# Decode attention over paged K and V: regrouping of the two page parts per ring half, the score matmuls and the value matmuls

A Trainium2 kernel in raw Bass, reviewed for correctness before it was run.

## The reference

~~~python
import math
import jax, jax.numpy as jnp
from jax import lax
import numpy as np
D_MODEL = 1024
BATCH = 1
SEQ = 1024
DEPTH = 1
DEC_BATCH = 8
DEC_SEQ = 1
PAST_LEN = 8192
PAGE_SIZE = 128
D_MIX = D_MODEL
ATTN_WIDTH = D_MIX // 2
S5_WIDTH = D_MIX - ATTN_WIDTH
HEAD_DIM = 64
V_DIM = 2 * HEAD_DIM
N_HEADS = ATTN_WIDTH // V_DIM
ROT_DIM = HEAD_DIM // 4
ROPE_THETA = 500000.0
Q_BLOCK = 128
S5_GROUP = 16
S5_GROUPS = S5_WIDTH // S5_GROUP
S5_STATE = 64
N_GROUPS_MOE = 4
EXP_PER_GROUP = 8
N_EXPERTS = N_GROUPS_MOE * EXP_PER_GROUP
TOP_K_IN_GROUP = 2
D_EXPERT = D_MODEL // 4
PROJ_COLS = 2 * N_HEADS * HEAD_DIM * 2 + N_HEADS * V_DIM + S5_WIDTH
EPS = 1e-5
NEG_INF = -1e30
kernel_name = "hymba_diffattn_s5_hmoe_step"
def rmsnorm(x, g):
    xf = x.astype(jnp.float32)
    y = xf * lax.rsqrt(jnp.mean(xf * xf, axis=-1, keepdims=True) + EPS)
    return (y * g.astype(jnp.float32)).astype(x.dtype)
def rope_partial(x, pos):
    inv = ROPE_THETA ** (-jnp.arange(0, ROT_DIM, 2, dtype=jnp.float32) / ROT_DIM)
    ang = pos.astype(jnp.float32)[:, None] * inv[None, :]
    cos = jnp.cos(ang)[None, :, None, :]
    sin = jnp.sin(ang)[None, :, None, :]
    xf = x.astype(jnp.float32)
    x1 = xf[..., :ROT_DIM // 2]
    x2 = xf[..., ROT_DIM // 2:ROT_DIM]
    out = jnp.concatenate([x1 * cos - x2 * sin, x2 * cos + x1 * sin, xf[..., ROT_DIM:]], axis=-1)
    return out.astype(x.dtype)
def diff_attend(q, k, v, q_pos, k_pos, lam, subln_g, lambda_init):
    s = jnp.einsum('bqhcd,bkhcd->bhcqk', q, k).astype(jnp.float32)
    mask = k_pos[None, :] <= q_pos[:, None]
    s = jnp.where(mask, s, NEG_INF)
    p = jax.nn.softmax(s, axis=-1)
    a = p[:, :, 0] - lam * p[:, :, 1]
    o = jnp.einsum('bhqk,bkhe->bqhe', a, v.astype(jnp.float32))
    o = o * lax.rsqrt(jnp.mean(o * o, axis=-1, keepdims=True) + EPS)
    o = o * subln_g.astype(jnp.float32) * (1.0 - lambda_init)
    return o.astype(v.dtype)
def s5_mix(u, h0_re, h0_im, a_re, a_im, log_dt, b_re, b_im, c_re, c_im, d_skip, w_glu, b_glu):
    nb, ns, _ = u.shape
    uf = u.astype(jnp.float32).reshape(nb, ns, S5_GROUPS, S5_GROUP)
    lam = lax.complex(a_re.astype(jnp.float32), a_im.astype(jnp.float32))
    dt = jnp.exp(log_dt.astype(jnp.float32))[:, None]
    lam_bar = jnp.exp(lam * dt)
    b_c = lax.complex(b_re.astype(jnp.float32), b_im.astype(jnp.float32))
    b_bar = ((lam_bar - 1.0) / lam)[:, :, None] * b_c
    bu = jnp.einsum('gph,bsgh->bsgp', b_bar, uf.astype(jnp.complex64))
    a = jnp.broadcast_to(lam_bar, bu.shape)
    def combine(e1, e2):
        a1, x1 = e1
        a2, x2 = e2
        return a1 * a2, a2 * x1 + x2
    a_cum, h = lax.associative_scan(combine, (a, bu), axis=1)
    h0 = lax.complex(h0_re.astype(jnp.float32), h0_im.astype(jnp.float32))
    h = h + a_cum * h0[:, None]
    c_c = lax.complex(c_re.astype(jnp.float32), c_im.astype(jnp.float32))
    y = jnp.real(jnp.einsum('ghp,bsgp->bsgh', c_c, h))
    y = y + d_skip.astype(jnp.float32).reshape(S5_GROUPS, S5_GROUP) * uf
    y = jax.nn.gelu(y.reshape(nb, ns, S5_WIDTH))
    y = y * jax.nn.sigmoid(y @ w_glu.astype(jnp.float32) + b_glu.astype(jnp.float32))
    h_last = h[:, -1]
    return y.astype(u.dtype), jnp.real(h_last), jnp.imag(h_last)
def hier_moe(h, w_rg, b_rg, w_re, b_re, w_gate, w_up, w_down):
    nb, ns, dm = h.shape
    t = h.reshape(-1, dm)
    gl = (t @ w_rg + b_rg).astype(jnp.float32)
    gp = jax.nn.softmax(gl, axis=-1)
    g_idx = jnp.argmax(gl, axis=-1)
    g_w = jnp.take_along_axis(gp, g_idx[:, None], axis=1)
    el = (jnp.einsum('td,gde->tge', t, w_re) + b_re).astype(jnp.float32)
    el = jnp.take_along_axis(el, g_idx[:, None, None], axis=1)[:, 0]
    ep = jax.nn.softmax(el, axis=-1)
    w2, i2 = lax.top_k(ep, TOP_K_IN_GROUP)
    w2 = w2 / jnp.sum(w2, axis=-1, keepdims=True)
    gid = g_idx[:, None] * EXP_PER_GROUP + i2
    comb = jnp.sum(jax.nn.one_hot(gid, N_EXPERTS, dtype=jnp.float32) * (g_w * w2)[..., None], axis=1)
    out = jnp.zeros(t.shape, jnp.float32)
    for e in range(N_EXPERTS):
        he = jax.nn.silu(t @ w_gate[e]) * (t @ w_up[e])
        out = out + comb[:, e:e + 1] * (he @ w_down[e]).astype(jnp.float32)
    return out.astype(h.dtype).reshape(nb, ns, dm)
def decoder_layer(x, pos, past_k, past_v, h0_re, h0_im, lambda_init,
                  ln1_g, w_in, lambda_q1, lambda_k1, lambda_q2, lambda_k2, subln_g,
                  s5_a_re, s5_a_im, s5_log_dt, s5_b_re, s5_b_im, s5_c_re, s5_c_im, s5_d, w_glu, b_glu,
                  w_out, ln2_g, w_router_group, b_router_group, w_router_expert, b_router_expert,
                  w_gate, w_up, w_down):
    nb, ns, _ = x.shape
    hn = rmsnorm(x, ln1_g)
    proj = hn @ w_in
    qk_w = 2 * N_HEADS * HEAD_DIM
    q = proj[..., :qk_w]
    k = proj[..., qk_w:2 * qk_w]
    v = proj[..., 2 * qk_w:2 * qk_w + N_HEADS * V_DIM].reshape(nb, ns, N_HEADS, V_DIM)
    u = proj[..., 2 * qk_w + N_HEADS * V_DIM:]
    q = rope_partial(q.reshape(nb, ns, 2 * N_HEADS, HEAD_DIM), pos) * (HEAD_DIM ** -0.5)
    k = rope_partial(k.reshape(nb, ns, 2 * N_HEADS, HEAD_DIM), pos)
    lam = (jnp.exp(jnp.sum(lambda_q1.astype(jnp.float32) * lambda_k1.astype(jnp.float32)))
           - jnp.exp(jnp.sum(lambda_q2.astype(jnp.float32) * lambda_k2.astype(jnp.float32)))
           + lambda_init)
    q5 = q.reshape(nb, ns, N_HEADS, 2, HEAD_DIM)
    if past_k is None:
        k5 = k.reshape(nb, ns, N_HEADS, 2, HEAD_DIM)
        n_blk = ns // Q_BLOCK
        qb = q5.reshape(nb, n_blk, Q_BLOCK, N_HEADS, 2, HEAD_DIM).transpose(1, 0, 2, 3, 4, 5)
        pb = pos.reshape(n_blk, Q_BLOCK)
        ob = lax.map(lambda qp: diff_attend(qp[0], k5, v, qp[1], pos, lam, subln_g, lambda_init), (qb, pb))
        attn = ob.transpose(1, 0, 2, 3, 4).reshape(nb, ns, ATTN_WIDTH)
    else:
        k_all = jnp.concatenate([past_k, k], axis=1).reshape(nb, -1, N_HEADS, 2, HEAD_DIM)
        v_all = jnp.concatenate([past_v, v], axis=1)
        k_pos = jnp.arange(k_all.shape[1], dtype=jnp.int32)
        attn = diff_attend(q5, k_all, v_all, pos, k_pos, lam, subln_g, lambda_init).reshape(nb, ns, ATTN_WIDTH)
    s5_out, h_re, h_im = s5_mix(u, h0_re, h0_im, s5_a_re, s5_a_im, s5_log_dt, s5_b_re, s5_b_im,
                                s5_c_re, s5_c_im, s5_d, w_glu, b_glu)
    x = x + jnp.concatenate([attn, s5_out], axis=-1) @ w_out
    x = x + hier_moe(rmsnorm(x, ln2_g), w_router_group, b_router_group, w_router_expert,
                     b_router_expert, w_gate, w_up, w_down)
    return x, k, v, h_re, h_im
def setup_inputs(seed: int = 0) -> dict:
    key = jax.random.key(seed)
    ks = jax.random.split(key, 40)
    f32 = jnp.float32
    n_pages = PAST_LEN // PAGE_SIZE
    n_pool = (DEC_BATCH * n_pages * 5) // 4
    def nrm(k, shape, scale):
        return jax.random.normal(k, shape, f32) * scale
    x_prompt = nrm(ks[0], (BATCH, SEQ, D_MODEL), 1.0)
    x_sample = nrm(ks[1], (DEC_BATCH, DEC_SEQ, D_MODEL), 1.0)
    cache_k = nrm(ks[2], (DEPTH, n_pool, PAGE_SIZE, 2 * N_HEADS, HEAD_DIM), 1.0)
    cache_v = nrm(ks[3], (DEPTH, n_pool, PAGE_SIZE, N_HEADS, V_DIM), 1.0)
    state_s5_re = nrm(ks[4], (DEPTH, DEC_BATCH, S5_GROUPS, S5_STATE), 0.5)
    state_s5_im = nrm(ks[5], (DEPTH, DEC_BATCH, S5_GROUPS, S5_STATE), 0.5)
    page_table = jax.random.permutation(ks[6], n_pool)[:DEC_BATCH * n_pages].reshape(DEC_BATCH, n_pages).astype(jnp.int32)
    ln1_g = 1.0 + nrm(ks[7], (DEPTH, D_MODEL), 0.01)
    w_in = nrm(ks[8], (DEPTH, D_MODEL, PROJ_COLS), D_MODEL ** -0.5)
    lambda_q1 = nrm(ks[9], (DEPTH, HEAD_DIM), 0.1)
    lambda_k1 = nrm(ks[10], (DEPTH, HEAD_DIM), 0.1)
    lambda_q2 = nrm(ks[11], (DEPTH, HEAD_DIM), 0.1)
    lambda_k2 = nrm(ks[12], (DEPTH, HEAD_DIM), 0.1)
    subln_g = 1.0 + nrm(ks[13], (DEPTH, V_DIM), 0.01)
    s5_a_re = -0.5 + nrm(ks[14], (DEPTH, S5_GROUPS, S5_STATE), 0.01)
    s5_a_im = math.pi * jnp.arange(S5_STATE, dtype=f32)[None, None, :] + nrm(ks[15], (DEPTH, S5_GROUPS, S5_STATE), 0.01)
    s5_log_dt = jax.random.uniform(ks[16], (DEPTH, S5_GROUPS), f32, minval=math.log(1e-3), maxval=math.log(1e-1))
    s5_b_re = nrm(ks[17], (DEPTH, S5_GROUPS, S5_STATE, S5_GROUP), (2 * S5_GROUP) ** -0.5)
    s5_b_im = nrm(ks[18], (DEPTH, S5_GROUPS, S5_STATE, S5_GROUP), (2 * S5_GROUP) ** -0.5)
    s5_c_re = nrm(ks[19], (DEPTH, S5_GROUPS, S5_GROUP, S5_STATE), S5_STATE ** -0.5)
    s5_c_im = nrm(ks[20], (DEPTH, S5_GROUPS, S5_GROUP, S5_STATE), S5_STATE ** -0.5)
    s5_d = nrm(ks[21], (DEPTH, S5_WIDTH), 0.5)
    w_glu = nrm(ks[22], (DEPTH, S5_WIDTH, S5_WIDTH), S5_WIDTH ** -0.5)
    b_glu = nrm(ks[23], (DEPTH, S5_WIDTH), 0.01)
    w_out = nrm(ks[24], (DEPTH, D_MIX, D_MODEL), D_MIX ** -0.5)
    ln2_g = 1.0 + nrm(ks[25], (DEPTH, D_MODEL), 0.01)
    w_router_group = nrm(ks[26], (DEPTH, D_MODEL, N_GROUPS_MOE), D_MODEL ** -0.5)
    b_router_group = nrm(ks[27], (DEPTH, N_GROUPS_MOE), 0.01)
    w_router_expert = nrm(ks[28], (DEPTH, N_GROUPS_MOE, D_MODEL, EXP_PER_GROUP), D_MODEL ** -0.5)
    b_router_expert = nrm(ks[29], (DEPTH, N_GROUPS_MOE, EXP_PER_GROUP), 0.01)
    w_gate = nrm(ks[30], (DEPTH, N_EXPERTS, D_MODEL, D_EXPERT), D_MODEL ** -0.5)
    w_up = nrm(ks[31], (DEPTH, N_EXPERTS, D_MODEL, D_EXPERT), D_MODEL ** -0.5)
    w_down = nrm(ks[32], (DEPTH, N_EXPERTS, D_EXPERT, D_MODEL), D_EXPERT ** -0.5)
    ln_f_g = 1.0 + nrm(ks[33], (D_MODEL,), 0.01)
    return {"x_prompt": x_prompt, "x_sample": x_sample, "cache_k": cache_k, "cache_v": cache_v,
            "state_s5_re": state_s5_re, "state_s5_im": state_s5_im, "page_table": page_table,
            "ln1_g": ln1_g, "w_in": w_in, "lambda_q1": lambda_q1, "lambda_k1": lambda_k1,
            "lambda_q2": lambda_q2, "lambda_k2": lambda_k2, "subln_g": subln_g,
            "s5_a_re": s5_a_re, "s5_a_im": s5_a_im, "s5_log_dt": s5_log_dt,
            "s5_b_re": s5_b_re, "s5_b_im": s5_b_im, "s5_c_re": s5_c_re, "s5_c_im": s5_c_im,
            "s5_d": s5_d, "w_glu": w_glu, "b_glu": b_glu, "w_out": w_out, "ln2_g": ln2_g,
            "w_router_group": w_router_group, "b_router_group": b_router_group,
            "w_router_expert": w_router_expert, "b_router_expert": b_router_expert,
            "w_gate": w_gate, "w_up": w_up, "w_down": w_down, "ln_f_g": ln_f_g}
def reference(x_prompt, x_sample, cache_k, cache_v, state_s5_re, state_s5_im, page_table,
              ln1_g, w_in, lambda_q1, lambda_k1, lambda_q2, lambda_k2, subln_g,
              s5_a_re, s5_a_im, s5_log_dt, s5_b_re, s5_b_im, s5_c_re, s5_c_im, s5_d, w_glu, b_glu,
              w_out, ln2_g, w_router_group, b_router_group, w_router_expert, b_router_expert,
              w_gate, w_up, w_down, ln_f_g):
    n_prompt, seq, _ = x_prompt.shape
    n_dec, dec_seq, _ = x_sample.shape
    past_len = page_table.shape[1] * cache_k.shape[2]
    pos_p = jnp.arange(seq, dtype=jnp.int32)
    pos_s = past_len + jnp.arange(dec_seq, dtype=jnp.int32)
    zeros_state = jnp.zeros((n_prompt, S5_GROUPS, S5_STATE), jnp.float32)
    xp, xs = x_prompt, x_sample
    kp_l, vp_l, hrp_l, hip_l, ks_l, vs_l, hrs_l, his_l = [], [], [], [], [], [], [], []
    for l in range(DEPTH):
        lambda_init = 0.8 - 0.6 * math.exp(-0.3 * l)
        lw = (ln1_g[l], w_in[l], lambda_q1[l], lambda_k1[l], lambda_q2[l], lambda_k2[l], subln_g[l],
              s5_a_re[l], s5_a_im[l], s5_log_dt[l], s5_b_re[l], s5_b_im[l], s5_c_re[l], s5_c_im[l],
              s5_d[l], w_glu[l], b_glu[l], w_out[l], ln2_g[l], w_router_group[l], b_router_group[l],
              w_router_expert[l], b_router_expert[l], w_gate[l], w_up[l], w_down[l])
        xp, kp, vp, hrp, hip = decoder_layer(xp, pos_p, None, None, zeros_state, zeros_state, lambda_init, *lw)
        past_k = cache_k[l, page_table].reshape(n_dec, past_len, 2 * N_HEADS, HEAD_DIM)
        past_v = cache_v[l, page_table].reshape(n_dec, past_len, N_HEADS, V_DIM)
        xs, ksn, vsn, hrs, his = decoder_layer(xs, pos_s, past_k, past_v, state_s5_re[l], state_s5_im[l],
                                               lambda_init, *lw)
        kp_l.append(kp); vp_l.append(vp); hrp_l.append(hrp); hip_l.append(hip)
        ks_l.append(ksn); vs_l.append(vsn); hrs_l.append(hrs); his_l.append(his)
    y_prompt = rmsnorm(xp, ln_f_g)
    y_sample = rmsnorm(xs, ln_f_g)
    new_k_prompt = jnp.stack(kp_l, axis=0)
    new_v_prompt = jnp.stack(vp_l, axis=0)
    new_s5_re_prompt = jnp.stack(hrp_l, axis=0)
    new_s5_im_prompt = jnp.stack(hip_l, axis=0)
    new_k_sample = jnp.stack(ks_l, axis=0)
    new_v_sample = jnp.stack(vs_l, axis=0)
    new_s5_re_sample = jnp.stack(hrs_l, axis=0)
    new_s5_im_sample = jnp.stack(his_l, axis=0)
    return (y_prompt, y_sample, new_k_prompt, new_v_prompt, new_s5_re_prompt, new_s5_im_prompt,
            new_k_sample, new_v_sample, new_s5_re_sample, new_s5_im_sample)
_drawn_inputs = setup_inputs
def setup_inputs(seed=0):
    import zlib
    import numpy as np
    out = dict(_drawn_inputs(seed))
    spreads = {}
    factors = {'ln1_g': 3.607,
     'lambda_q1': 3.7,
     'lambda_k1': 8.0,
     'subln_g': 4.483,
     's5_a_re': 3.954,
     'b_glu': 8.0,
     'ln2_g': 2.881,
     'b_router_group': 4.38,
     'b_router_expert': 3.676,
     'ln_f_g': 5.685}
    for name, (base, spread) in spreads.items():
        noise = np.random.default_rng([zlib.crc32(name.encode()), seed]).standard_normal(out[name].shape)
        drawn = base * np.exp(spread * noise) if base else spread * noise
        out[name] = __import__('jax').numpy.asarray(drawn.astype(out[name].dtype))
    for name, factor in factors.items():
        out[name] = (out[name] * factor).astype(out[name].dtype)
    return out
~~~

## The kernel before

This version passed the check below.

Parts that the change does not touch are left out, as marked.

~~~python
import numpy as np
import concourse.bass as bass
from concourse import mybir
from contextlib import ExitStack
SEQ, NB, D = 1024, 8, 1024
TT = SEQ + NB
KD = D // 128
NT = SEQ // 128
H, HD, VD = 4, 64, 128
QKW = 2 * H * HD
PROJ = 4 * QKW
NPAGE, PG = 64, 128
POOL = NB * NPAGE * 5 // 4
RING = 16
GRP = 8
TURNS = NPAGE // RING
SPP = 4
NPASS = NB // SPP
UPB = NPAGE // GRP
NROT = 8
G5, W5, P5 = 32, 16, 64
NP5 = G5 // 2
NQ = 4
GQ, JQ = G5 // NQ, NP5 // NQ
CH = 8
NC = SEQ // CH
UC, HC = NC + 2 * NB, NC + 2 * NB + 1
NE, EG, NG = 32, 8, 4
DE = D // 4
CAP = 128 - NB
MAXT = 52
EPS = 1e-5
NEG = -1e30
LINIT = 0.8 - 0.6
MAGIC = 12582912.0
GELU_C = float(np.sqrt(2.0 / np.pi))
C_ID, C_ONE, C_UP, C_MASK = 0, 128, 256, 384
C_SUM = 512
C_NEG = 640
C_M0, C_M1 = 656, 672
C_I8, C_I32, C_THR, C_TOK, C_VAL, C_TI = 688, 696, 728, 737, 746, 755
C_NH = C_TI + 128
C_END = C_NH + 1
BANKS = 6
HALVES = ("u", "k", "v", "q", "out")
PAGE_US, PAGE_LAG, PACE = 6.0, 3.6, 7.1
QP = 4
PARTS = GRP // QP
def psum_keys(unit):
    k, a = unit[0], unit[1:]
    first = len(a) > 1 and a[-1] == 0
    return {
        "stats": [(("ss",), 2)], "dqkv": [(("dp",), 1)], "dprep": [(("rep",), 2), (("dqt",), 1)],
# ... lines 54 to 68 left out
def streams():
    dec = []
    for x in range(NPASS):
        for t in range(TURNS):
            for g in range(2):
                for y in range(SPP):
# ... lines 75 to 77 left out
        for y in range(SPP):
            b = SPP * x + y
            for t in range(TURNS):
                for g in range(2):
                    late = [(("pt", x), 1.2)] if t + g + y == 0 else [(dec[-2][0], 1.2)] if t + g == 0 else []
                    dec.append((("V", x, y, t, g), 1.95, late))
                    if t + g == 0 and y:
                        dec[-1], dec[-2] = dec[-2], dec[-1]
            dec.append((("ov", b), 0.4, [(("V", x, y, TURNS - 1, 1), 1.5)]))
    dec += [(("dout",), 0.1, [(("ov", NB - 1), 1.0)]), (("dout2",), 0.2, [(("dout",), 2.0)]),
            (("out", NT), 4.0, [(("dout2",), 1.0), (("out", NT - 1, 1, 1), 0.0)]), (("hn", NT), 0.0, [(("out", NT), 2.0)]),
            (("hs", NT), 0.0, [(("hn", NT), 2.5)]), (("hT", NT), 1.0, [(("hs", NT), 0.8)]),
            (("r", NT), 1.1, [(("hT", NT), 0.6), (("r", NT - 1), 0.0)])]
    half = 3.56
    proj = []
    for n in range(4):
        for a in range(2):
            proj += [(("u", n, a, f), half, []) for f in range(2)]
    for i in range(NT):
        proj += [(("k", i, f), half, []) for f in range(2)]
        if i:
            proj.append((("kt", i - 1), 0.6, [(("k", i - 1, 1), 3.5)]))
    proj.append((("v", 0, 0), half, []))
    proj.append((("kt", NT - 1), 0.6, [(("k", NT - 1, 1), 3.5)]))
    proj.append((("v", 0, 1), half, []))
    for i in range(1, NT):
        proj += [(("v", i, f), half, []) for f in range(2)]
    qs = []
    for i in range(NT):
        x = [(("qt", i - 2), 1.5)] if i >= 2 else [(("v", NT - 1, 1), 0)]
        qs += [(("q", i, 0), half, x), (("q", i, 1), half, [])]
    qt = [(("qt", i), 0.6, [(("q", i, 1), 3.5)] + ([(("S", i - 1, H - 1), 0)] if i else [])) for i in range(NT)]
    S, C, T, O = [], [], [], []
    heads = [(i, h) for i in range(NT) for h in range(H)]
    for n, (i, h) in enumerate(heads):
        w = 0.128 * (i + 1)
        x = [(("qt", i), 1.5)] + ([(("O",) + heads[n - 2], 0)] if n >= 2 else [])
# ... lines 115 to 117 left out
        x = [(("T", i, h), 0.5 + 0.8 * w)]
        if h == 0 and i:
            x.append((("ot", i - 1), 0))
        O.append((("O", i, h), 0.2 + 0.37 * (i + 1), x))
# ... lines 122 to 135 left out
    for n in range(4):
        late += [(("glu", n, a), half, [(("ld1",), 14.0)]) for a in range(2)]
    late += [(("glu", 4, 0), 2.0, [])]
    late += [(("ld3",), 0.0, [(("O", NT - 1, H - 1), 0.1)])]
    fin = []
    for i in range(NT):
        x = [(("ld3",), 9.0), (("glu", 4, 0), 2.5), (("ot", NT - 1), 1.0)]
        late += [(("out", i, a, f), half, x) for a in range(2) for f in range(2)]
        fin += [(("hn", i), 0.0, [(("out", i, 1, 1), 1.2)]), (("hs", i), 0.0, [(("hn", i), 2.8)]),
                (("hT", i), 1.0, [(("hs", i), 1.0)]), (("r", i), 0.7, [(("hT", i), 1.7)])]
# ... lines 146 to 155 left out
def make_plan():
# ... lines 157 to 162 left out
    def place(unit):
        p, spots = nxt, []
        for key, n in psum_keys(unit):
            if n == 2 and p % 2:
                p = (p + 1) % BANKS
            spots.append((p, n))
            p = (p + n) % BANKS
        return p, spots
    while True:
        heads = []
        for rank, k in enumerate(lists):
            if at[k] < len(lists[k]):
                unit, cost, after = lists[k][at[k]]
# ... lines 176 to 190 left out
        for p, n in spots:
            for b in range(p, p + n):
                free[b] = t + hold(unit)
                later = ("bG",) + unit[1:] if unit[0] == "bY" else unit[:-1] + (1,) if unit[0] in HALVES and len(unit) > 2 else None
                if later:
                    free[b] = never
# ... lines 197 to 206 left out
def banks(plan):
    spot, held, count, p = {}, [None] * BANKS, [0] * BANKS, 0
    for unit in plan:
        for key, n in psum_keys(unit):
            if n == 2 and p % 2:
                p = (p + 1) % BANKS
            count[p] += 1
# ... lines 214 to 218 left out
def hymba_step(nc, io):
    f32, i32, u32 = mybir.dt.float32, mybir.dt.int32, mybir.dt.uint32
    ALU, ACT, AX = mybir.AluOpType, mybir.ActivationFunctionType, mybir.AxisListType.X
    MUL, ADD, SUB, MAX, MIN = ALU.mult, ALU.add, ALU.subtract, ALU.max, ALU.min
    PLAN = [u + x for u in make_plan() for x in ([(p,) for p in range(PARTS)] if u[0] in ("K", "V") else [()])]
    SPOT, USES = banks(PLAN)
    POW = {}
    for unit in PLAN:
        if unit[0] in ("stats", "dout", "hn") or (unit[0] == "O" and unit[2] == H - 1):
            POW[unit] = len(POW)
    ctx = ExitStack()
    with ctx:
        def sb(name, shape, dt=f32):
            return ctx.enter_context(nc.sbuf_tensor(name, shape, dt))
        def sem(name):
            return ctx.enter_context(nc.semaphore(name))
# ... lines 235 to 242 left out
        xm = sb("xm", [128, KD, TT])
        ring = sb("ring", [128, RING, 512])
        dv = sb("dv", [NB, QKW])
        qpad = sb("qpad", [128, H, NB, 32])
        knT = sb("knT", [128, H, NB])
        sall = sb("sall", [128, TURNS, 512])
        snew = sb("snew", [128, NB])
        ptn = sb("ptn", [NB, 128])
# ... lines 251 to 270 left out
        V = region(4096, NT * QKW, "p (t n) -> p t n", t=NT)
# ... lines 272 to 275 left out
        P = region(13312, 4096, "p (s c n) -> p s c n", s=2, c=2)
# ... lines 277 to 287 left out
        AB = [region(19584 + 512 * m, 512) for m in range(2)]
        PB = region(20608, 1024, "p (m j r h) -> p m j r h", m=2, j=JQ, r=CH)
        E = region(20608, 1024, "p (m j c) -> p m j c", m=2, j=JQ)
        T5 = region(21632, 1024, "p (g q) -> p g q", g=GQ)
        U = region(22656, GQ * UC, "p (g c) -> p g c", g=GQ)
# ... lines 293 to 325 left out
        R = [region(b, SEQ, "p (t n) -> p t n", t=NT) for b in (21504, 22528)]
        TO = [region(b, NT * MAXT, "p (t n) -> p t n", t=NT) for b in (23552, 23968)]
        OH = [region(24384 + 256 * c, 256, "p (t e) -> p t e", t=NT) for c in range(2)]
        OHs = region(24896, 288, "p (t e) -> p t e", t=NT + 1)
        xmf, ringf = xm[:, :, :].rearrange("p k n -> p (k n)"), ring[:, :, :].rearrange("p a n -> p (a n)")
        WX = [region(21504, 6144), ringf[:, 0:6144], region(9216, 6144), xmf[:, 0:6144]]
        Wgu = [w[:, 0:4096].rearrange("p (k n) -> p k n", k=KD) for w in WX]
        Wdn = [w[:, 4096:6144].rearrange("p (k n) -> p k n", k=2) for w in WX]
        hg = [qpad[:, :, :, :].rearrange("p h b n -> p (h b n)"), ringf[:, 6144:7168]]
        hgT = [x.rearrange("p (k n) -> p k n", k=KD) for x in (region(28280, 1024), xmf[:, 6144:7168])]
        yb = [region(15360 + 1024 * s, 1024) for s in range(2)]
# ... lines 337 to 340 left out
        SC = ctx.enter_context(nc.psum_tensor("SC", [128, 512], f32))
        OD = ctx.enter_context(nc.psum_tensor("OD", [128, 512], f32))
        nkP, mxT, mbP, lP, aP = OD[0:32, 0:NB], OD[0:1, 128:256], OD[:, 256:257], OD[:, 257:258], OD[:, 260:264]
        WA = ctx.enter_context(nc.psum_tensor("WA", [128, 512 * BANKS], f32))
        W = [WA[:, 1024 * i:1024 * i + 1024] for i in range(3)]
# ... lines 346 to 349 left out
        s_xk = [sem(f"s_xk{k}") for k in range(KD)]
        s_pg = [sem(f"s_pg{k}") for k in range(RING // QP)]
        s_pgfree = sem("s_pgfree")
        s_tab = sem("s_tab")
        s_sq, s_sqread, s_xg, s_rstd, s_rep = sem("s_sq"), sem("s_sqread"), sem("s_xg"), sem("s_rstd"), sem("s_rep")
# ... lines 355 to 373 left out
        s_xo, s_sq2, s_h2, s_h2T = (sem(x) for x in (
            "s_xo", "s_sq2", "s_h2", "s_h2T"))
        s_hst = [sem(f"s_hst{n}") for n in range(2)]
        s_fx = sem("s_fx")
        s_rexp, s_rex2, s_oh, s_lst, s_route = (sem(x) for x in ("s_rexp", "s_rex2", "s_oh", "s_lst", "s_route"))
        m_w = [sem(f"m_w{n}") for n in range(4)]
        m_hg = [sem(f"m_hg{n}") for n in range(2)]
        m_st = [sem(f"m_st{n}") for n in range(2)]
        m_sd = [sem(f"m_sd{n}") for n in range(2)]
        m_T, m_hT, m_gu, m_th, m_he, m_heT, m_heS, m_y, m_ys = (sem(x) for x in (
            "m_T", "m_hT", "m_gu", "m_th", "m_he", "m_heT", "m_heS", "m_y", "m_ys"))
        s_stored = sem("s_stored")
        s_row, s_col = sem("s_row"), sem("s_col")
        f_g = s_xk + [sem("f_gd")]
        f_gf, f_x, f_sq, f_ms, f_rs, f_out, f_st = (sem(x) for x in (
            "f_gf", "f_x", "f_sq", "f_ms", "f_rs", "f_out", "f_st"))
        def slot(*key):
            p, n = SPOT[key][0:2]
            return WA[:, 512 * p:512 * p + 512 * n]
        def filled(*key):
            return ps_full[SPOT[key][0]], SPOT[key][2]
        def full_sem(*key):
            return ps_full[SPOT[key][0]]
        def free_sem(*key):
            return ps_free[SPOT[key][0]]
        def vacant(eng, *key):
            for p, count in SPOT[key][3]:
                eng.wait_ge(ps_free[p], count)
        def ytile(y):
            return tqv[:, y, :, :]
        def ypsum(n, y):
            return slot("Y", n, y).rearrange("p (e c) -> p e c", e=2)[:, :, 0:2 * (NC + NB)]
        block = ctx.enter_context(nc.Block())
        @block.sync
        def _(sp):
            sp.dma_start(ptab[:, :], io["page_table"]).then_inc(s_tab, 16)
            for k in range(KD):
                sp.dma_start(xm[:, k, :], io["xT"][k, :, :]).then_inc(s_xk[k], 16)
                for n, w in enumerate((w_q, w_k, w_v, w_u)):
                    sp.dma_start(w[:, k, :], io["w_in"][n, k, :, :]).then_inc(s_wk[k], 16)
            sp.wait_ge(s_tab, 16)
            page_regs = [ctx.enter_context(sp.register(f"page{j}")) for j in range(GRP)]
            def eight(cache, first, unit, half):
                sp.load(page_regs, ptab[0:1, bass.ds(first, GRP)])
                pages = [sp.snap(x, min_val=0, max_val=POOL - 1) for x in page_regs]
                for j, page in enumerate(pages):
                    if j % QP == 0:
                        sp.wait_ge(s_pgfree, unit * PARTS + (j // QP + 1))
                    sp.dma_start(ring[:, GRP * half + j, :], cache[bass.ds(page, 1), :, :]
                                 .rearrange("a p n -> p (a n)")).then_inc(s_pg[PARTS * half + j // QP], 16)
            with sp.Fori(0, NPASS) as x:
                with sp.Fori(0, TURNS) as t:
                    for g in range(2):
                        for y in range(SPP):
                            eight(io["cacheK"], x * (SPP * NPAGE) + t * RING + (NPAGE * y + GRP * g),
                                  x * (2 * SPP * UPB) + t * (2 * SPP) + (SPP * g + y), y % 2)
                with sp.Fori(0, SPP) as y:
                    with sp.Fori(0, TURNS) as t:
                        for g in range(2):
                            eight(io["cacheV"], x * (SPP * NPAGE) + y * NPAGE + t * RING + GRP * g,
                                  x * (2 * SPP * UPB) + y * UPB + t * 2 + (SPP * UPB + g), g)
            def weights(e, v):
                sp.dma_start(Wgu[v], io["w_gu"][e, :, :, :].rearrange("a p k n -> p (a k) n")).then_inc(m_w[v], 16)
                sp.dma_start(Wdn[v], io["w_dn"][e, :, :, :].rearrange("a p k n -> p (a k) n")).then_inc(m_w[v], 16)
            sp.wait_ge(s_route, 1)
            weights(slice(0, 1), 0)
            sp.wait_ge(s_pgfree, RING // QP + NB * 2 * NPAGE // QP)
            weights(slice(1, 2), 1)
            sp.wait_ge(*filled("o", NT))
            weights(slice(2, 3), 2)
            weights(slice(3, 4), 3)
            n4 = sp.value_load(plan_t[0:1, MAXT:MAXT + 1], min_val=NE // 4, max_val=MAXT // 4)
            with sp.Fori(1, n4) as q:
                for v in range(4):
                    e = sp.value_load(plan_t[0:1, bass.ds(4 * q + v, 1)], min_val=0, max_val=NE - 1)
                    sp.wait_ge(m_y, 4 * q + (v - 3))
                    weights(bass.ds(e, 1), v)
            sp.wait_ge(s_stored, 1)
            for i in range(NT):
                for c in range(2):
                    sp.dma_start(yg[i][c], io["y_scratch"][SEQ * c + 128 * i:SEQ * c + 128 * i + 128, :]).then_inc(f_g[i], 16)
            for i in range(NT + 1):
                sp.wait_ge(f_out, i + 1)
                if i < NT:
                    sp.dma_start(io["y_p"][i, :, :], x1[:, i, :]).then_inc(f_st, 16)
                else:
                    sp.dma_start(io["y_s"], x1[0:NB, NT, :]).then_inc(f_st, 16)
            sp.wait_ge(f_st, 16 * (NT + 1))
        @block.gpsimd
        def _(gp):
            gp.dma_start(consts[:, :], io["consts"]).then_inc(s_cst, 16)
            gp.dma_start(colw[:, :], io["colw"]).then_inc(s_cst, 16)
            gp.dma_start(rope[:, :, :], io["rope"]).then_inc(s_cst, 16)
            gp.dma_start(br[:, :], io["b_r"].partition_broadcast(128)).then_inc(s_cst, 16)
            gp.dma_start(wr[:, :, :], io["w_r"]).then_inc(s_cst, 16)
# ... lines 469 to 472 left out
            def stats():
                gp.memset(qpad[:, :, :, :], 0.0).then_inc(s_qbd, 1)
                gp.wait_ge(s_cst, 96)
                root(rstd[:, :], ("stats",))
# ... lines 477 to 495 left out
            def u(n, a, f):
                if a == 1 and f == 1:
                    gp.wait_ge(s_u, 2 * n + 2)
                    gp.dma_start(io["u_scratch"][n, :, :, :], ustage[n % 2]).then_inc(s_ust[n % 2], 16)
# ... lines 500 to 572 left out
            def gather(q, v):
                gp.indirect_dma_start(hg[v % 2][0:CAP, :], None, io["h2_scratch"],
                                      bass.IndirectOffsetOnAxis(ap=idc[0:CAP, v:v + 1], axis=0))\
                    .then_inc(m_hg[v % 2], 16)
            def scatter(q, v):
                gp.wait_ge(m_ys, 4 * q + (v + 1))
                gp.dma_start(io["y_dec"][bass.ds(4 * NB * q + NB * v, NB), :], yb[v % 2][CAP:128, :]).then_inc(m_sd[v % 2], 16)
                gp.indirect_dma_start(io["y_scratch"], bass.IndirectOffsetOnAxis(ap=idc[0:CAP, 4 + v:5 + v], axis=0),
                                      yb[v % 2][0:CAP, :], None).then_inc(m_st[v % 2], 16)
            def lists():
# ... lines 583 to 589 left out
            for unit in PLAN:
                if unit[0] in todo:
                    todo[unit[0]](*unit[1:])
            gp.wait_ge(s_pgfree, RING // QP + NB * 2 * NPAGE // QP)
            gather(0, 1)
            gp.wait_ge(*filled("r", NT - 1))
# ... lines 596 to 608 left out
            for c in range(2):
                gp.indirect_dma_start(yg[NT][c][0:NB, :], None, io["y_dec"][0:NE * NB, :],
                                      bass.IndirectOffsetOnAxis(ap=rows[0:NB, c:c + 1], axis=0)).then_inc(f_g[NT], 16)
            def inv_rms(i):
                gp.wait_ge(f_ms, i + 1)
# ... lines 614 to 625 left out
        def _(act):
# ... lines 627 to 632 left out
            def dqkv():
                act.wait_ge(*filled("dp"))
                for n, out in enumerate((qk[0:NB, 0:QKW], qk[0:NB, QKW:2 * QKW], dv[:, :], du)):
                    act.activation(out, slot("dp")[32 * n:32 * n + NB, 0:QKW], ACT.Copy)
                act.drain().then_inc(free_sem("dp"), 1)
# ... lines 638 to 711 left out
            def K(x, t, g, y, p):
                if y < SPP - 1 or p < PARTS - 1:
                    return
                if t == 0 and g == 0 and x:
                    act.wait_ge(s_pv, SPP * x)
                act.wait_ge(s_score, 2 * (TURNS * x + t) + g + 1)
                act.activation(sall[:, t, 256 * g:256 * g + 256], (SC, OD)[g][:, 0:256],
                               ACT.Copy).then_inc(s_evac, 1)
            def m3(x):
# ... lines 721 to 805 left out
            def turned(q, v):
                act.wait_ge(m_heT, 4 * q + (v + 1))
                act.activation(heT_[v % 2], (SC, OD)[v % 2][:, 0:256], ACT.Copy, scale=0.5).then_inc(m_heS, 1)
            def store(q, v, first=False):
                act.wait_ge(m_y, 4 * q + (v + 1))
# ... lines 811 to 841 left out
        def _(dve):
# ... lines 843 to 948 left out
            def S(i, h):
                n, w = H * i + h, 128 * (i + 1)
                for c in range(2):
                    dve.wait_ge(*filled("S", i, h, c))
                    S = slot("S", i, h, c)
# ... lines 954 to 993 left out
            def m1(x):
# ... lines 995 to 999 left out
                dve.tensor_tensor(snew[0:32, :], nkP, consts[0:32, C_NEG + NB * x:C_NEG + NB * x + NB], ADD)
                dve.wait_ge(s_evac, 2 * TURNS * (x + 1))
                dve.drain()
                dve.reduce_max(mrow[:, 0:1], sall[:, :, :].rearrange("p t n -> p (t n)"), AX)
# ... lines 1004 to 1063 left out
            def s5a():
# ... lines 1065 to 1092 left out
                L = [(Lp[:, 0, k, :], Lp[:, 1, k, :]) for k in range(CH + 1)]
# ... lines 1094 to 1113 left out
                B = (bc[:, 0, 0, :, :], bc[:, 0, 1, :, :])
# ... lines 1115 to 1178 left out
            def bH(n):
                A, B = (x.rearrange("p (j c) -> p j c", j=JQ) for x in AB)
                X = [Hs[:, m, :, NB + 1:NB + 1 + NC] for m in range(2)]
# ... lines 1182 to 1329 left out
            def pick_b(lo, hi):
# ... lines 1331 to 1336 left out
                gh4 = ghot[:, t, :].unsqueeze(3).to_broadcast([128, m, NG, EG])
                for c, hot in enumerate((hot1, hot2)):
                    out = OH[c] if lo == 0 else OH8[c].unsqueeze(1)
                    dve.tensor_tensor(out.rearrange("p t (g e) -> p t g e", g=NG), gh4,
# ... lines 1341 to 1426 left out
            def lists():
                X = MAXT - NE
# ... lines 1429 to 1473 left out
            for unit in PLAN:
                if unit[0] in todo:
                    todo[unit[0]](*unit[1:])
            def silu(q, v, more=True):
                gu = W[2][:, 512 * (v % 2):512 * (v % 2) + 512]
                if more:
                    dve.tensor_copy(idc[:, v:v + 1], ids[:, bass.ds(4 * q + (v + 4), 1)])
                dve.wait_ge(m_th, 4 * q + (v + 1))
                dve.tensor_copy(idc[:, 4 + v:5 + v], dst[:, bass.ds(4 * q + v, 1)])
                dve.scalar_tensor_tensor(he[v % 2], tg[v % 2], 1.0, gu[:, 0:DE], ADD, MUL)
                dve.drain()
# ... lines 1485 to 1536 left out
        def _(pe):
            def mm(out, lhsT, rhs, first=True, last=True, **kw):
                return pe.matmul(out, lhsT, rhs, start=first, stop=last, **kw)
            def stats():
                pe.nop().then_inc(s_pgfree, RING // QP)
                pe.wait_ge(s_cst, 96)
                for k in range(KD):
                    pe.wait_ge(s_sq, k + 1)
                    for out, c0, c1 in ((slot("ss")[:, 0:512], 0, 512), (slot("ss")[:, 512:SEQ], 512, SEQ),
                                        (SC[:, 0:NB], SEQ, TT)):
                        last = mm(out, ones, sq[:, k % 2, c0:c1], k == 0, k == KD - 1)
                    last.then_inc(s_sqread, 1)
# ... lines 1549 to 1551 left out
                for t in range(NT + 1):
                    cols = sumrow[:, 128 * t:128 * t + 128] if t < NT else sumrow[:, SEQ:TT]
                    last = mm(OD[0:(NB if t == NT else 128), t:t + 1], cols, ones[0:1, 0:1], True, True,
                              skip_group_check=True)
                last.then_inc(s_col, 1)
            def dqkv():
                pe.wait_ge(s_xg, KD)
                vacant(pe, "dp")
                for k in range(KD):
                    pe.wait_ge(s_wk[k], 64)
                    for n, w in enumerate((w_q, w_k, w_v, w_u)):
                        last = mm(slot("dp")[32 * n:32 * n + NB, 0:512], xm[:, k, SEQ:TT], w[:, k, :], k == 0, k == KD - 1)
                last.then_inc(full_sem("dp"), 1)
# ... lines 1565 to 1610 left out
                w = 128 * (i + 1)
                pe.wait_ge(s_qT, i + 1)
                pe.wait_ge(s_kT, i + 1)
                for c in range(2):
                    vacant(pe, "S", i, h, c)
                    for a in range(0, w, 512):
                        b = min(w, a + 512)
                        last = mm(slot("S", i, h, c)[:, a:b], qT[64 * c:64 * c + 64, h, :],
                                  kT[64 * c:64 * c + 64, h, a:b])
                    last.then_inc(full_sem("S", i, h, c), 1)
            def T(i, h):
                n = H * i + h
                pe.wait_ge(s_comb, n + 1)
                vacant(pe, "AT", i, h)
                for j in range(i + 1):
                    last = pe.transpose(slot("AT", i, h)[:, 128 * j:128 * j + 128],
                                        P[:, n % 2, 0, 128 * j:128 * j + 128], ident)
                last.then_inc(full_sem("AT", i, h), 1)
            def O(i, h):
                n = H * i + h
                vacant(pe, "O", i, h)
                pe.wait_ge(s_ATs, n + 1)
                pe.wait_ge(s_v, i + 1)
                for j in range(i + 1):
                    last = mm(slot("O", i, h)[:, 0:VD], P[:, n % 2, 1, 128 * j:128 * j + 128],
                              V[:, j, VD * h:VD * h + VD], j == 0, j == i)
                last.then_inc(full_sem("O", i, h), 1)
            def ot(i):
                pe.wait_ge(s_att, i + 1)
                vacant(pe, "oT", i)
                for h in range(H):
                    last = pe.transpose(slot("oT", i)[:, 128 * h:128 * h + 128], att[:, 128 * h:128 * h + 128], ident)
                last.then_inc(full_sem("oT", i), 1)
            def landed(x, unit, half, p):
                pe.wait_ge(s_pg[PARTS * half + p], 16 * QP * (SPP * UPB * x + unit // 2 + 1))
            def K(x, t, g, y, p):
                if t + g + y + p == 0:
                    pe.wait_ge(s_qbd, 2)
                    pe.wait_ge(s_rstd, 1)
                    if x:
                        pe.wait_ge(s_ad, SPP * x)
                landed(x, 2 * SPP * t + SPP * g + y, y % 2, p)
                if t and y + p == 0:
                    pe.wait_ge(s_evac, 2 * (TURNS * x + t) + g - 1)
                for h in range(H):
                    for c in range(2 * p, 2 * p + 2):
                        last = mm((SC, OD)[g][32 * c:32 * c + 32, 0:256], qpad[:, h, SPP * x + y, :],
                                  ring[:, GRP * (y % 2) + 2 * c:GRP * (y % 2) + 2 * c + 2, 128 * h:128 * h + 128],
                                  h + y == 0, h == H - 1 and y == SPP - 1, skip_group_check=True)
                if y < SPP - 1 or p < PARTS - 1:
                    last.then_inc(s_pgfree, 1)
                    return
                last.then_inc(s_score, 1)
                pe.wait_ge(s_score, 2 * (TURNS * x + t) + g + 1)
                pe.nop().then_inc(s_pgfree, 1)
            def m1(x):
                pe.wait_ge(s_evac, 2 * TURNS * (x + 1))
                for y in range(SPP):
                    for h in range(H):
                        last = mm(nkP, qpad[:, h, SPP * x + y, :], knT[:, h, :], h + y == 0, h == H - 1 and y == SPP - 1)
                last.then_inc(s_nk, 1)
            def m2(x):
                pe.wait_ge(s_m1, x + 1)
                pe.transpose(mxT, mrow[:, 0:1], ident).then_inc(s_mT, 1)
            def m3(x):
                pe.wait_ge(s_mrep, x + 1)
                mm(mbP, mrep[:, :, :].rearrange("a j e -> a (j e)"), ones[0:1, 0:1]).then_inc(s_mb, 1)
            def pt(x):
                pe.wait_ge(s_pexp, x + 1)
                for n in range(4):
                    vacant(pe, "PT", x, n)
                    for j in range(4):
                        last = pe.transpose(slot("PT", x, n)[:, 128 * j:128 * j + 128],
                                            sall[:, n, 128 * j:128 * j + 128], ident)
                    last.then_inc(full_sem("PT", x, n), 1)
                vacant(pe, "PTn", x)
                pe.transpose(slot("PTn", x)[0:NB, 0:128], snew[:, :], ident).then_inc(full_sem("PTn", x), 1)
                pe.wait_ge(s_l, x + 1)
                mm(lP, consts[:, C_SUM:C_SUM + 128], mrow[:, 2:3]).then_inc(s_lP, 1)
            def Vv(x, y, r, g, p):
                if r + g + p == 0:
                    if y:
                        pe.wait_ge(s_o4, SPP * x + y)
                    else:
                        pe.wait_ge(s_ptw, x + 1)
                landed(x, SPP * UPB + UPB * y + 2 * r + g, g, p)
                for j in range(QP * p, QP * p + QP):
                    t, q, c = j // 2, j % 2, j % 4
                    blk = sall[:, r, 256 * g + 128 * q:256 * g + 128 * q + 128]
                    last = mm(SC[32 * c:32 * c + 32, :], blk[:, 32 * t:32 * t + 32], ring[:, GRP * g + j, :],
                              r == 0 and g == 0 and j < 4, r == TURNS - 1 and g == 1 and j >= 4 and c > 0,
                              skip_group_check=True)
                last.then_inc(s_pgfree, 1)
                if r == TURNS - 1 and g == 1 and p == PARTS - 1:
                    mm(SC[0:32, :], ptn[:, 0:32], dv[:, :], False, True, skip_group_check=True).then_inc(s_pv, 1)
            def ov(b):
                pe.wait_ge(s_o4, b + 1)
                for h in range(H):
                    last = mm(aP[:, h:h + 1], o4s[:, 128 * h:128 * h + 128], wmap[:, SPP, h:h + 1])
                last.then_inc(s_aP, 1)
            def dout():
                pe.wait_ge(s_ad2, 1)
                vacant(pe, "dss")
                mm(slot("dss")[0:32, 0:1], aD2[:, :, :].rearrange("p h b -> p (h b)"), ones[:, 0:1])\
                    .then_inc(full_sem("dss"), 1)
            def dout2():
                pe.wait_ge(s_ad2, 2)
                vacant(pe, "drep")
                mm(slot("drep")[:, 0:H * NB], ones[0:32, :], dg32).then_inc(full_sem("drep"), 1)
            def bP(n):
                pe.wait_ge(s_pA, n + 1)
                vacant(pe, "pt", n)
                for q in range(8):
                    m, j = divmod(q, JQ)
                    last = pe.transpose(slot("pt", n)[:, 128 * q:128 * q + 128],
                                        PB[:, m, j, :, :].rearrange("p r h -> p (r h)"), ident)
                last.then_inc(full_sem("pt", n), 1)
            def bK(n):
                pe.wait_ge(s_pB, n + 1)
                vacant(pe, "kk", n)
                for j in range(JQ):
                    for e in range(2):
                        p = slice(64 * e, 64 * e + 64)
                        c = 512 * e + 128 * j
                        for m, C in enumerate((CLr, CLn)):
                            last = mm(slot("kk", n)[:, c:c + 128], Bt[p, m, j, :, :].rearrange("p s h -> p (s h)"),
                                      C[p, j, 0:CH, :].rearrange("p s h -> p (s h)"), m == 0, m == 1)
                last.then_inc(full_sem("kk", n), 1)
            def bX(n, j):
                pe.wait_ge(s_u5, 16 * (CH + 3) * (n + 1))
                pe.wait_ge(s_pt5, n + 1)
                vacant(pe, "X", n, j)
                w = NC + NB
                for m in range(2):
                    for e in range(2):
                        last = mm(slot("X", n, j)[64 * e:64 * e + 64, w * m:w * m + w], PT5[:, m, j, 64 * e:64 * e + 64],
                                  U[:, 4 * e + j, NB:UC], skip_group_check=True)
                last.then_inc(full_sem("X", n, j), 1)
            def bY(n, y):
# ... lines 1750 to 1754 left out
                for l in range(2):
                    for e in range(2):
# ... lines 1757 to 1759 left out
                        o = slot("Y", n, y)[:, 512 * e + w * l:512 * e + w * l + w]
                        mm(o, T5[:, g, :], U[:, g, 0:w], True, False, skip_group_check=True)
                        mm(o, CLr[p, j, 1:CH + 1, :].rearrange("p s h -> p (s h)"), Hs[p, 0, j, 0:w], False, False,
                           skip_group_check=True)
                        last = mm(o, CLn[p, j, 1:CH + 1, :].rearrange("p s h -> p (s h)"), Hs[p, 1, j, 0:w], False, True,
                                  skip_group_check=True)
                last.then_inc(full_sem("Y", n, y), 1)
            def glu(n, a):
# ... lines 1768 to 1816 left out
            def rank_():
                pe.wait_ge(s_oh, 1)
                vacant(pe, "rank")
                rank = slot("rank")[:, 0:288]
                mm(rank, consts[:, C_UP:C_UP + 128], OHs.rearrange("p t e -> p (t e)"), True, False,
                   skip_group_check=True)
                for i in range(NT):
                    n = NT - i
                    last = mm(rank[:, 32 * (i + 1):288], ones, OHs[:, i:i + 1, :].to_broadcast([128, n, NE]),
                              False, i == NT - 1, skip_group_check=True)
                last.then_inc(full_sem("rank"), 1)
            def ids_():
                pe.wait_ge(s_lst, 2)
                vacant(pe, "ids")
                for c in range(2):
                    for i in range(NT):
                        last = mm(slot("ids")[:, 0:MAXT], R[c][:, i, :], TO[c][:, i, :], c + i == 0,
                                  c == 1 and i == NT - 1)
                last.then_inc(full_sem("ids"), 1)
            def turn(q, v, out=None):
# ... lines 1837 to 1866 left out
            def turn_he(q, v):
                pe.wait_ge(m_he, 4 * q + (v + 1))
                for k in range(2):
                    last = pe.transpose((SC, OD)[v % 2][:, 128 * k:128 * k + 128], he[v % 2][:, 128 * k:128 * k + 128],
                                        ident)
                last.then_inc(m_heT, 1)
            def down(q, v, first=False):
                pe.wait_ge(m_heS, 4 * q + (v + 1))
                if not (first and v == 0):
                    pe.wait_ge(m_ys, 4 * q + v)
                for a in range(2):
# ... lines 1878 to 1881 left out
            def step(q, v, first=False, last=False):
                turn_he(q, v)
                if not (last and v == 3):
                    gate_up(q, v + 1)
                if not (last and v >= 2):
                    turn(q, v + 2)
                if first and v == 0:
                    settled(2, 3)
                down(q, v, first)
# ... lines 1891 to 1897 left out
            for v in range(4):
                step(0, v, first=True)
            with pe.Fori(1, n3) as q:
                for v in range(4):
                    step(q, v)
            for v in range(4):
                step(n3, v, last=True)
def constants():
    c = np.zeros((128, C_END), np.float32)
# ... lines 1907 to 1969 left out
SCRATCH = {"u_scratch": (NQ, 128, CH, NC), "us_scratch": (NQ, 128, NB), "y5_scratch": (NQ, 128, CH, NC),
           "ys_scratch": (NQ, 128, NB), "h2_scratch": (SEQ, D), "y_scratch": (2 * SEQ + MAXT * 128, D), "y_dec": (MAXT * NB, D)}
OUTS = {
# ... lines 1973 to 1975 left out
def kernel(**inputs):
# ... lines 1977 to 1980 left out
    io = {k[3:]: nc.dram_tensor(k, v.shape, mybir.dt.from_np(v.dtype), kind="ExternalInput").ap()
          for k, v in arrays.items()}
    for k, shape in OUTS.items():
        io[k] = nc.dram_tensor(f"out_{k}", shape, mybir.dt.float32, kind="ExternalOutput").ap()
    for k, shape in SCRATCH.items():
        io[k] = nc.dram_tensor(k, shape, mybir.dt.float32, kind="Internal").ap()
# ... lines 1987 to 1997 left out
~~~

## The change

Each ring half holds eight cache pages, loaded and released in two parts of four. The change makes part 0 the even pages and part 1 the odd pages, so each part feeds all four 32-partition column groups of the PE array. Score matmuls become 128 columns wide, one page each, cycling over the four quadrants. Value matmuls use quadrant `j // 2`, so consecutive matmuls again land in different column groups. Score layout, page counts and semaphore totals are meant to stay as they were.

~~~diff
--- before.py
+++ after.py
@@ -415,13 +415,13 @@
             page_regs = [ctx.enter_context(sp.register(f"page{j}")) for j in range(GRP)]
             def eight(cache, first, unit, half):
                 sp.load(page_regs, ptab[0:1, bass.ds(first, GRP)])
                 pages = [sp.snap(x, min_val=0, max_val=POOL - 1) for x in page_regs]
-                for j, page in enumerate(pages):
-                    if j % QP == 0:
-                        sp.wait_ge(s_pgfree, unit * PARTS + (j // QP + 1))
-                    sp.dma_start(ring[:, GRP * half + j, :], cache[bass.ds(page, 1), :, :]
-                                 .rearrange("a p n -> p (a n)")).then_inc(s_pg[PARTS * half + j // QP], 16)
+                for n, j in enumerate((0, 2, 4, 6, 1, 3, 5, 7)):
+                    if n % QP == 0:
+                        sp.wait_ge(s_pgfree, unit * PARTS + (n // QP + 1))
+                    sp.dma_start(ring[:, GRP * half + j, :], cache[bass.ds(pages[j], 1), :, :]
+                                 .rearrange("a p n -> p (a n)")).then_inc(s_pg[PARTS * half + n // QP], 16)
             with sp.Fori(0, NPASS) as x:
                 with sp.Fori(0, TURNS) as t:
                     for g in range(2):
                         for y in range(SPP):
@@ -1652,12 +1652,12 @@
                 landed(x, 2 * SPP * t + SPP * g + y, y % 2, p)
                 if t and y + p == 0:
                     pe.wait_ge(s_evac, 2 * (TURNS * x + t) + g - 1)
                 for h in range(H):
-                    for c in range(2 * p, 2 * p + 2):
-                        last = mm((SC, OD)[g][32 * c:32 * c + 32, 0:256], qpad[:, h, SPP * x + y, :],
-                                  ring[:, GRP * (y % 2) + 2 * c:GRP * (y % 2) + 2 * c + 2, 128 * h:128 * h + 128],
-                                  h + y == 0, h == H - 1 and y == SPP - 1, skip_group_check=True)
+                    for c in range(4):
+                        last = mm((SC, OD)[g][32 * c:32 * c + 32, 128 * p:128 * p + 128], qpad[:, h, SPP * x + y, :],
+                                  ring[:, GRP * (y % 2) + 2 * c + p, 128 * h:128 * h + 128],
+                                  h + y + p == 0, h == H - 1 and y == SPP - 1, skip_group_check=True)
                 if y < SPP - 1 or p < PARTS - 1:
                     last.then_inc(s_pgfree, 1)
                     return
                 last.then_inc(s_score, 1)
@@ -1693,13 +1693,13 @@
                         pe.wait_ge(s_o4, SPP * x + y)
                     else:
                         pe.wait_ge(s_ptw, x + 1)
                 landed(x, SPP * UPB + UPB * y + 2 * r + g, g, p)
-                for j in range(QP * p, QP * p + QP):
-                    t, q, c = j // 2, j % 2, j % 4
+                for j in range(p, GRP, PARTS):
+                    t, q, c = j // 2, j % 2, j // 2
                     blk = sall[:, r, 256 * g + 128 * q:256 * g + 128 * q + 128]
                     last = mm(SC[32 * c:32 * c + 32, :], blk[:, 32 * t:32 * t + 32], ring[:, GRP * g + j, :],
-                              r == 0 and g == 0 and j < 4, r == TURNS - 1 and g == 1 and j >= 4 and c > 0,
+                              r + g + p == 0, r == TURNS - 1 and g == 1 and p == PARTS - 1 and c > 0,
                               skip_group_check=True)
                 last.then_inc(s_pgfree, 1)
                 if r == TURNS - 1 and g == 1 and p == PARTS - 1:
                     mm(SC[0:32, :], ptn[:, 0:32], dv[:, :], False, True, skip_group_check=True).then_inc(s_pv, 1)
~~~

## The check

The check is the build for the chip, then a run in the instruction-level simulator with its race detector on. The run must end, and the outputs must be finite and agree with the reference within bounds. The ways it can end:

A. it passes
B. a data race: two accesses to the same memory (SBUF, PSUM or DRAM) that nothing orders, a PSUM bank conflict among them
C. a semaphore race: a wait that different increments can meet, or an increment or clear that is not ordered with a wait and can change what the wait sees
D. deadlock or hang: instructions wait on each other for ever, whether the build finds the cycle, the simulator stops, or the run times out
E. NaN or inf turns up in an output or on the way
F. wrong values: finite, but they differ from the reference by more than the check allows
G. a read of memory that was never written or still holds another tile's data, or an access out of bounds
H. the build refuses the kernel: no space, an operand or instruction that the hardware rules do not allow, or a check of the builder such as low-precision accumulation
I. the chip stops the program with an error

## The review, before the run

**Ring slots.** SP now loads `(0, 2, 4, 6, 1, 3, 5, 7)`, with part `n // QP`. Part 0 therefore holds the even slots and part 1 the odd ones. PE's K reads `ring[:, GRP * (y % 2) + 2 * c + p, ...]` for c in 0..3, which for p=0 is 0,2,4,6 and for p=1 is 1,3,5,7. V reads `range(p, GRP, PARTS)`, the same sets. Load, use and release agree on the members of a part.

**s_pgfree.** SP waits for `unit * PARTS + (n // QP + 1)`, and the count starts at 4. Unit 2 part 0 waits for 5, so unit 0 part 0 has been released. In general the wait 2u+p+1 means that part p of unit u-2 is done, and that part held the same slots. The total is 4 + 128·2 = 260, which equals `RING // QP + NB * 2 * NPAGE // QP`, so the later reuse of the ring for weights and gathers stays guarded. The increment sits on the last matmul of a part, and PE completes in order.

**s_pg.** Each part still has four DMAs of 16 on one semaphore. `landed` waits for 64·(32x + unit//2 + 1), a full cumulative count. The next refill of the part cannot start before PE releases it, so no later DMA can fill the count early.

**Score layout.** Before, quadrant c held pages 2c and 2c+1 in columns 0:128 and 128:256. Now page 2c+p goes to rows 32c and columns 128p, the same place. ACT copies `[:, 0:256]` of all 128 partitions, and every one of those cells is written. The transposes and the `blk` slices with t = j//2, q = j%2 still match.

**Score accumulation: the place that deserves the least trust.** Only p=0, y=0, h=0 carries start, and it writes columns 0:128. Columns 128:256 are first written by p=1 with start False.
- The Trainium skill's PSUM page says that a starting matmul clears the written-bits over the whole 2 KiB bank in the quadrants it writes. SC and OD are `[128, 512]` fp32, one bank each.
- All four c's start before any p=1 matmul, so p=1's first write finds clear bits and overwrites. y=1..3 then accumulate.
- Had start stayed at `h + y == 0`, p=1 would have cleared the bits of columns 0:128, and y=1 would have overwritten page 2c's score. `h + y + p == 0` avoids that.
- p=0 raises stop at y=3 before p=1 has finished. Stop has no effect on the bits, and `skip_group_check=True` is set.
- A simulator that cleared only the addressed columns would add turn 1 onto turn 0 here. That is the residual risk.

**Value accumulation.** p=0 visits j = 0,2,4,6, so c = 0..3 once each, and `r + g + p == 0` starts every quadrant exactly once over all 512 columns. The final part stops c = 1..3, and the `ptn` matmul closes quadrant 0. Moving a page from quadrant j%4 to j//2 is harmless. The old code already mixed score quadrant j//2 with output quadrant j%4, so the later weighting by `wmap` cannot depend on a page's quadrant.

**Evacuation of SC and OD.** PE now writes all quadrants from part 0 on. The guards `s_evac` at `y + p == 0`, `s_ad` at the start of a pass, and `s_o4` or `s_ptw` at `r + g + p == 0` precede part 0 in PE order. `s_score` rises on the last matmul of y=3, p=1. No read overlaps a write.

**Shapes and registers.** The rhs is `[128, 128]`, the output 32 × 128, and the base partitions are multiples of 32. All eight pages are snapped before the loop, so `pages[j]` may be taken in any order.

**Numerics.** A score cell still sums the same h and y terms in the same order. Value sums are regrouped across quadrants, which is only fp32 rounding.

**Deadlock.** SP still waits part 0 then part 1, and PE consumes them in that order.

Chances: A 88%, B 2%, C 1%, D 1%, E 1%, F 5%, G 1%, H 1%, I 0%.

Forecast: A.

## The result

The version passed the check. It also gave the right result on a Trainium2 chip.

## An earlier try

An earlier version of this change gave wrong values:

~~~text
output 0 (1, 1024, 1024): relative error 7.105e-06 (under 2e-2 is asked for); farthest at (0, 111, 78): 1.8857362270355225 for 1.885128140449524
output 1 (8, 1, 1024): relative error 4.401e-01 (under 2e-2 is asked for); farthest at (0, 0, 894): -18.723501205444336 for 6.012073993682861
output 2 (1, 1, 1024, 8, 64): relative error 5.929e-07 (under 2e-2 is asked for); farthest at (0, 0, 42, 4, 4): -11.429888725280762 for -11.429865837097168
output 3 (1, 1, 1024, 4, 128): relative error 5.950e-07 (under 2e-2 is asked for); farthest at (0, 0, 549, 0, 108): -13.810457229614258 for -13.810434341430664
output 4 (1, 1, 32, 64): relative error 8.921e-05 (under 2e-2 is asked for); farthest at (0, 0, 24, 52): -0.1650010049343109 for -0.16480067372322083
output 5 (1, 1, 32, 64): relative error 7.566e-05 (under 2e-2 is asked for); farthest at (0, 0, 24, 62): -0.10008877515792847 for -0.09996922314167023
output 6 (1, 8, 1, 8, 64): relative error 4.321e-07 (under 2e-2 is asked for); farthest at (0, 4, 0, 4, 38): 9.855941772460938 for 9.855931282043457
output 7 (1, 8, 1, 4, 128): relative error 4.307e-07 (under 2e-2 is asked for); farthest at (0, 0, 0, 2, 41): -13.1788969039917 for -13.178889274597168
[cut]
~~~

From that version to this one:

~~~diff
--- before.py
+++ after.py
@@ -1650,19 +1650,19 @@
                     if x:
                         pe.wait_ge(s_ad, SPP * x)
                 landed(x, 2 * SPP * t + SPP * g + y, y % 2, p)
                 if t and y + p == 0:
                     pe.wait_ge(s_evac, 2 * (TURNS * x + t) + g - 1)
                 for h in range(H):
                     for c in range(4):
                         last = mm((SC, OD)[g][32 * c:32 * c + 32, 128 * p:128 * p + 128], qpad[:, h, SPP * x + y, :],
                                   ring[:, GRP * (y % 2) + 2 * c + p, 128 * h:128 * h + 128],
-                                  h + y == 0, h == H - 1 and y == SPP - 1, skip_group_check=True)
+                                  h + y + p == 0, h == H - 1 and y == SPP - 1, skip_group_check=True)
                 if y < SPP - 1 or p < PARTS - 1:
                     last.then_inc(s_pgfree, 1)
                     return
                 last.then_inc(s_score, 1)
                 pe.wait_ge(s_score, 2 * (TURNS * x + t) + g + 1)
                 pe.nop().then_inc(s_pgfree, 1)
             def m1(x):
                 pe.wait_ge(s_evac, 2 * TURNS * (x + 1))
                 for y in range(SPP):
~~~

## Which parts matter

Each of these was run through the same check:

- the change without its part at lines 419 to 423 (from `for j, page in enumerate(pages):`) of the kernel before: failed with a data race ("RaceCondition: Single-core race (core 0) / READ(ring) without proper synchronization with prior op WRITE(ring) that updates s_pg1 to 16, but this READ only waited on s_pg1 >= 0. The prior op is SDMA packets on HWDGE queue of SP (qSPDynamicHW) engines 0,1,2,3,4,5,6,7,8,9,10,11,12,13,14,15 (#45 on engine 0). / Prior Instruction I-169 :  SP DMACopy out=[dt.float32@ring_set+2048:[[8192, 128], [1, 512]], R64[SP_bcreg0_lo:SP_bcreg0_hi]] in=[dt.float32@in_cacheK_set:R[SP_tmp_167][[512, 128], [1, 512]], R64[SP_bcreg0_lo:SP_bcreg0_hi]] queue=qSPDynamicHW mode=Cop")
- the change without its part at lines 1656 to 1659 (from `for c in range(2 * p, 2 * p + 2):`) of the kernel before: failed with a data race ("RaceCondition: Single-core race (core 0) / READ(ring) without proper synchronization with prior op WRITE(ring) that updates s_pg1 to 16, but this READ only waited on s_pg1 >= 0. The prior op is SDMA packets on HWDGE queue of SP (qSPDynamicHW) engines 0,1,2,3,4,5,6,7,8,9,10,11,12,13,14,15 (#45 on engine 0). / Prior Instruction I-169 :  SP DMACopy out=[dt.float32@ring_set+512:[[8192, 128], [1, 512]], R64[SP_bcreg0_lo:SP_bcreg0_hi]] in=[dt.float32@in_cacheK_set:R[SP_tmp_167][[512, 128], [1, 512]], R64[SP_bcreg0_lo:SP_bcreg0_hi]] queue=qSPDynamicHW mode=Copy")
- the change without its part at lines 1697 to 1701 (from `for j in range(QP * p, QP * p + QP):`) of the kernel before: failed with a data race ("RaceCondition: Single-core race (core 0) / READ(ring) without proper synchronization with prior op WRITE(ring) that updates s_pg1 to 1040, but this READ only waited on s_pg1 >= 1024. The prior op is SDMA packets on HWDGE queue of SP (qSPDynamicHW) engines 0,1,2,3,4,5,6,7,8,9,10,11,12,13,14,15 (#301 on engine 0). / Prior Instruction I-783 :  SP DMACopy out=[dt.float32@ring_set+512:[[8192, 128], [1, 512]], R64[SP_bcreg0_lo:SP_bcreg0_hi]] in=[dt.float32@in_cacheV_set:R[SP_tmp_781][[512, 128], [1, 512]], R64[SP_bcreg0_lo:SP_bcreg0_hi]] queue=qSPDynamicHW mod")

## Why

The change moves the boundary between the two parts of a ring half. It holds because three pieces of code agree on that boundary and because the start flag follows it.

**The members of a part.**
- SP loads `(0, 2, 4, 6, 1, 3, 5, 7)` and signals `s_pg[PARTS * half + n // QP]`, so part 0 is the even slots.
- K reads slot `2 * c + p` and V reads `range(p, GRP, PARTS)`, which are the same sets.
- `landed` waits on one part's semaphore only, so a slot of part 1 that is read in part 0 is read unordered.

The left-out runs decide this, each with a data race on `ring`.
- With the old loader, K's part 0 still reads slots 0, 2, 4 and 6. The reported write is `ring_set+2048`, which is 4 · 512, or slot 4. It signals `s_pg1`, on which the reader had only waited `>= 0`.
- With the old K, part 0 reads slots 0 to 3. The write is at offset 512, slot 1, now in part 1.
- With the old V, the write is slot 1 again, with `s_pg1` going to 1040 against a wait of 1024. Pass 0 has 32 K units, 16 per half, and 16 · 64 = 1024. So 1040 is the first part-1 DMA of the V stage's first unit.

**Release.** Both parts still hold four pages, and `s_pgfree` starts at 4. The wait `unit * PARTS + (n // QP + 1)` equals 2u+p+1, so it needs 2(u−2)+p+1 releases by PE. That covers part p of unit u−2, which held the same slots.

**Score accumulation.** Part 0 writes columns 0:128 of each quadrant and part 1 writes columns 128:256 of the same bank. The start flag is `h + y + p == 0`, so each quadrant has one start per turn and group. Part 1's first write finds clear bits and overwrites.

The earlier try had `h + y == 0`, so part 1 started again at y=0, h=0. That cleared the bits of columns 0:128 after part 0 had summed y=0 there. The next part 0 matmul, y=1, h=0, then overwrote instead of adding, and the even pages' scores for y=0 were lost.

The printed result fits this. Output 1, the decode output, has relative error 4.401e-01, and its farthest element lies in sample 0, which is y=0 of pass 0. Output 0, the prompt, is at 7.105e-06. The printed values are finite, and the second start raised no error; the matmuls carry `skip_group_check=True`.

The two runs together show that the simulator's clear reaches beyond the addressed columns. A clear of only those columns would have made the earlier try right. It would also have left part 1 without a fresh start in this version.

**Value accumulation.** Part 0's j of 0, 2, 4, 6 gives `j // 2` = 0, 1, 2, 3, so `r + g + p == 0` starts each quadrant once. Had `j % 4` stayed, part 0 would have visited 0, 2, 0, 2. Quadrants 0 and 2 would have been started twice, and quadrants 1 and 3 never. That would give wrong sums (not run).

**Evacuation.** All four quadrants are now written from part 0 on. The wait `2 * (TURNS * x + t) + g - 1` stands at `t and y + p == 0`, so in every turn after a pass's first it comes before all of them and covers the same bank's previous turn.

**Not settled.** The old-V run stopped at the race, so it says nothing about the quadrant choice or the start flag in V. The full per-sample errors of the earlier try are not printed, and outputs 8 and 9 are cut. That `wmap` does not depend on a page's quadrant rests on the pass, since the code that fills it is left out. No run shows whether the new matmul order is faster.

## On a chip

The simulator's reach of a start matmul is a model, and this kernel needs columns 128:256 cleared by a start that addresses only 0:128. The Trainium skill's PSUM page reports that reach as measured on trn2 silicon, and the result says this version was also right on a Trainium2 chip. No chip run of the earlier try is shown.

## The review in hindsight

The forecast was right, and the deciding step was the score accumulation. The review named it as the place of least trust. It went from the bank-wide clear to two consequences: that part 1 needs no start of its own, and that a second start would do harm. Its sentence "Had start stayed at `h + y == 0`, p=1 would have cleared the bits of columns 0:128" describes exactly the earlier try that gave wrong values.

The check of part members was also the right one. It listed the slots for the loader, K and V side by side, and the three left-out runs show that any one of them out of step is a race.

The residual risk it kept, a simulator that clears only the addressed columns, could not be closed from the printed code. The earlier try's wrong values now close it. One detail was loose: for the last part of a turn and group (y=3, p=1) the release sits on a `pe.nop()` behind a wait on `s_score`, not on the part's last matmul. The claim about `wmap` was an inference from the old mixing of `j // 2` and `j % 4`, since the code itself is left out, and the pass agrees with it.

## What to carry to other kernels

When a matmul over a column range is split into column slices of one PSUM bank, count the start flags per bank and 32-partition quadrant, not per slice. A second start while the first slice is still accumulating clears the bits of the first slice, and the first slice's next accumulating matmul overwrites the partial sum, without an error where the matmuls carry `skip_group_check=True`. Check too that the one start is issued before any other slice's first matmul in that bank and quadrant. When the grouping of buffers under shared semaphores changes, list the members of each group for the loader and for every reader, because here each side left on the old grouping was a race.
